# A change to a kernel

A Trainium2 kernel in raw Bass. Each change is traced through the code before it is run; then its result is given, and at the end why.

## The inputs

From the reference program:

~~~python
D_MODEL = 1024
BATCH = 1
SEQ = 1024
DEPTH = 2
N_EVEN = (DEPTH + 1) // 2
N_ODD = DEPTH // 2
MLA_HEADS = 8
MLA_NOPE = 64
MLA_ROPE = 32
MLA_V = 64
MLA_Q_RANK = 256
MLA_KV_RANK = 128
MLA_COLS = MLA_Q_RANK + MLA_KV_RANK + MLA_ROPE
MLA_SCALE = (MLA_NOPE + MLA_ROPE) ** -0.5
Q_BLOCK = 128
GDN_HEADS = 8
GDN_DK = 64
GDN_DV = 64
GDN_CONV = 4
GDN_CHUNK = 64
GDN_QKV = GDN_HEADS * (2 * GDN_DK + GDN_DV)
GDN_COLS = GDN_QKV + 2 * GDN_HEADS + GDN_HEADS * GDN_DV
HY_IN = MLA_COLS + GDN_COLS
HY_MIX = MLA_HEADS * MLA_V + GDN_HEADS * GDN_DV
RET_HEADS = 8
RET_DK = D_MODEL // RET_HEADS
RET_DV = 2 * D_MODEL // RET_HEADS
RET_CHUNK = 128
RET_IN = RET_HEADS * (2 * RET_DK + 2 * RET_DV)
RET_MIX = RET_HEADS * RET_DV
N_GROUPS = 4
EXPERTS_PER_GROUP = 8
N_EXPERTS = N_GROUPS * EXPERTS_PER_GROUP
TOP_K_IN_GROUP = 2
EXPERT_FF = 512
MOE_BLOCK = 128
ROPE_BASE = 10000.0
LN_EPS = 1e-5
RMS_EPS = 1e-6
DEEPNORM_ALPHA = (2.0 * DEPTH) ** 0.25
N_MOD = 6
~~~

The reference program's inputs, by name, type and shape:

~~~text
x: float32 [1, 1024, 1024]
c: float32 [1, 1024]
positions: int32 [1, 1024]
ada_w: float32 [2, 1024, 6144]
ada_b: float32 [2, 6144]
ln_mix_g: float32 [2, 1024]
ln_mix_b: float32 [2, 1024]
ln_ffn_g: float32 [2, 1024]
ln_ffn_b: float32 [2, 1024]
hy_w_in: float32 [1, 1024, 2480]
mla_q_norm: float32 [1, 256]
mla_w_uq: float32 [1, 256, 768]
mla_kv_norm: float32 [1, 128]
mla_w_ukv: float32 [1, 128, 1024]
gdn_conv_w: float32 [1, 4, 1536]
gdn_a_log: float32 [1, 8]
gdn_dt_bias: float32 [1, 8]
gdn_norm: float32 [1, 64]
hy_w_out: float32 [1, 1024, 1024]
ret_w_in: float32 [1, 1024, 6144]
ret_gn_g: float32 [1, 2048]
ret_gn_b: float32 [1, 2048]
ret_w_out: float32 [1, 2048, 1024]
moe_w_group: float32 [2, 1024, 4]
moe_b_group: float32 [2, 4]
moe_w_expert: float32 [2, 1024, 32]
moe_b_expert: float32 [2, 32]
moe_w_gate: float32 [2, 32, 1024, 512]
moe_w_up: float32 [2, 32, 1024, 512]
moe_w_down: float32 [2, 32, 512, 1024]
~~~

## The kernel

This version passes the check below. Parts that the changes do not touch are left out, as marked.

~~~python
import math
from contextlib import ExitStack
import numpy as np
import concourse.bass as bass
from concourse import mybir
from concourse.alu_op_type import AluOpType as ALU
P = 128
D = 1024
T = 1024
NT = T // P
KD = D // P
DEPTH = 2
NMOD = 6
# ... lines 14 to 17 left out
HEADS = 8
# ... lines 19 to 23 left out
CONV = 4
QKV = HEADS * 3 * GD
CT = QKV // P
HY_IN = MLA_COLS + QKV + 2 * HEADS + HEADS * GD
RDK, RDV = 128, 256
# ... lines 29 to 49 left out
class Chain:
    def __init__(self, eng, sem, base=0):
        self.eng, self.sem, self.base, self.n = eng, sem, base, 0
    def mark(self, ins):
        ins.then_inc(self.sem, 1)
        self.n += 1
    def do(self, ins):
        self.mark(ins)
        self.eng.wait_ge(self.sem, self.base + self.n)
class Program:
    def __init__(self, nc, io):
        self.nc, self.io = nc, io
        self.keep = ExitStack()
        self.stages, self.left, self.cleared = 0, [], []
    def sb(self, ctx, name, shape, dt=F32):
        return ctx.enter_context(self.nc.sbuf_tensor(name, shape, dt))
    def ps(self, ctx, name, shape, dt=F32):
        return ctx.enter_context(self.nc.psum_tensor(name, shape, dt))
    def sems(self, ctx, tag, *names):
        while self.cleared and self.cleared[0][0] < self.stages:
            for h in self.cleared.pop(0)[1]:
                self.nc.release_semaphore(h)
        got = [self.nc.alloc_semaphore(f"{tag}_{n}") for n in names]
        ctx.callback(self.left.extend, got)
        return got
    def columns(self, t):
        return self.hT[:, :, t * P:(t + 1) * P]
    def keep_warm(self, pe, bank, n):
        for _ in range(n):
            pe.matmul(bank, self.ident[:, :], self.cos[:, :, :].rearrange("p t f -> p (t f)"), start=True, stop=True,
                      skip_group_check=True)
# ... lines 81 to 91 left out
        return ctx.enter_context(self.nc.Block(no_gpsimd_drain=True))
def ada_panel(io, v, kk):
    layer, m = v // NMOD, v % NMOD
    return io["ada_w"][layer, kk * P:(kk + 1) * P, m * D:(m + 1) * D]
def constants(g, x, hw):
    nc, io = g.nc, g.io
    k = g.keep
    g.ident = g.sb(k, "ident", [P, P])
    g.ones = g.sb(k, "ones", [P, P])
    g.upto = g.sb(k, "upto", [P, P])
    g.before = g.sb(k, "before", [P, P])
    g.future = g.sb(k, "future", [P, P])
    g.futureT = g.sb(k, "futureT", [P, P])
    g.cos = g.sb(k, "cos", [P, NT, NFREQ])
# ... lines 106 to 111 stand in the diff
    g.iota = g.sb(k, "iota", [P, P])
    g.tok = g.sb(k, "tok", [P, 2, NT])
    g.low_half = g.sb(k, "low_half", [P, 1])
    g.quarter = g.sb(k, "quarter", [P, 1])
    NV = DEPTH * NMOD * KD
    with ExitStack() as ctx:
        iota_i = g.sb(ctx, "iota_i", [P, P], I32)
        tok_i = g.sb(ctx, "tok_i", [P, NT], I32)
# ... lines 120 to 126 stand in the diff
        ang = g.sb(ctx, "ang", [P, NT, NFREQ])
        turn = g.sb(ctx, "turn", [P, NT, NFREQ])
        turn_i = g.sb(ctx, "turn_i", [P, NT, NFREQ], I32)
        wada = g.sb(ctx, "wada", [P, FIRST, KD, D])
        part = g.sb(ctx, "part", [P, D])
        pv = g.ps(ctx, "pv", [P, 512])
        pm = g.ps(ctx, "pm", [P, 512])
        (vec_in, pos_in, consts, posf, angs, rope_arg, ropes, turned, colsok, cactok, added, freqs, parts,
         weighed) = g.sems(
            ctx, "c", "vec_in", "pos_in", "consts", "posf", "angs", "rope_arg", "ropes", "turned", "colsok", "cactok",
            "added", "freqs", "parts", "weighed")
        w_in = g.sems(ctx, "c", *[f"w_in{i}" for i in range(FIRST * KD)])
        block = g.stage(ctx)
        @block.sync
        def _(sp):
            sp.dma_start(rows[NV:NV + KD, :], io["c"].rearrange("b (k p) -> (b k) p", p=P)).then_inc(vec_in, 16)
            sp.dma_start(rows[0:NV, :], io["ada_b"].rearrange("l (n p) -> (l n) p", p=P)).then_inc(vec_in, 16)
# ... lines 144 to 150 stand in the diff
            for t in range(NT):
                sp.dma_start(g.xin[:, t, :], x[t * P:(t + 1) * P, :]).then_inc(g.x_in, 16)
            hw.loads(sp, io)
        @block.gpsimd
        def _(pool):
            with nc.allow_non_contiguous_dma(reason="1024 positions, once"):
                pool.dma_start(pos_i[:, :], io["positions"].rearrange("b (t p) -> p (b t)", p=P)).then_inc(pos_in, 16)
            ch = Chain(pool, consts)
# ... lines 159 to 180 left out
            ch.mark(pool.tensor_scalar(g.tok[:, 1, :], g.tok[:, 0, :], float(T), None, ALU.add))
            ch.do(pool.tensor_scalar(g.low_half[:, :], g.tok[:, 0, 0:1], P // 2 + 0.5, None, ALU.is_gt))
            ch.mark(pool.tensor_scalar(g.quarter[:, :], g.tok[:, 0, 0:1], REST + 0.5, None, ALU.is_gt))
            ch.do(pool.tensor_scalar(last[:, :], g.tok[:, 0, 0:1], CAP + 0.5, None, ALU.is_gt))
            ch.do(pool.tensor_tensor(g.quarter[:, :], g.quarter[:, :], g.low_half[:, :], ALU.add))
            ch.do(pool.tensor_tensor(g.quarter[:, :], g.quarter[:, :], last[:, :], ALU.add))
# ... lines 187 to 196 stand in the diff
                for n in range(KD):
                    mm = pe.matmul(pm[:, n:n + 1], wada[:, 0, kk, n * P:(n + 1) * P], g.cact[:, kk:kk + 1],
                                   start=(kk == 0 and n == 0), stop=(kk == KD - 1), skip_group_check=True)
            mm.then_inc(weighed, 1)
            pe.wait_ge(parts, KD)
            for n in range(KD):
                mm = pe.matmul(pm[:, KD + n:KD + n + 1], part[:, n * P:(n + 1) * P], g.ones[:, 0:1],
                               start=True, stop=True, skip_group_check=True)
# ... lines 205 to 207 left out
        C2 = float(np.float32(TWO_PI - C1))
        C3 = float(TWO_PI - C1 - C2)
        @block.vector
# ... lines 211 to 217 stand in the diff
            dve.wait_ge(freqs, NFREQ)
            for t in range(NT):
                ch.mark(dve.tensor_scalar(ang[:, t, :], freq[:, :], pos[:, t:t + 1], None, ALU.mult))
# ... lines 221 to 233 left out
            ch = Chain(dve, parts)
            for kk in range(KD):
                dve.wait_ge(w_in[KD + kk], 16)
                if kk == 0:
                    ch.do(dve.tensor_scalar(part[:, :], wada[:, 1, kk, :], g.cact[:, kk:kk + 1], None, ALU.mult))
                else:
                    ch.do(dve.scalar_tensor_tensor(out=part[:, :], in0=wada[:, 1, kk, :],
# ... lines 241 to 247 stand in the diff
            dve.wait_ge(added, 1)
            dve.tensor_scalar(g.mod[:, 0, 1, :], g.mod[:, 0, 1, :], 1.0, None, ALU.add).then_inc(added, 1)
        @block.scalar
        def _(act):
            act.wait_ge(colsok, 1)
            act.activation(g.cact[:, :], g.cols[:, NV:NV + KD], ACT.Silu).then_inc(cactok, 1)
            for n, table in enumerate((g.sin, g.cos)):
                act.wait_ge(rope_arg, n + 1)
                act.activation(table[:, :, :], table[:, :, :], ACT.Sin).then_inc(ropes, 1)
# ... lines 257 to 267 stand in the diff
                pe.wait_ge(out, t)
            for j in range(4):
                kk = 4 * half + j
                mm = pe.transpose(self.pt[half][:, j * P:(j + 1) * P], z[:, kk * P:(kk + 1) * P], self.g.ident[:, :])
# ... lines 272 to 277 stand in the diff
        ins.then_inc(self.act_out, 1)
    def vector(self, dve, t, out):
        dve.wait_ge(self.turned, 2 * t + 2)
        for kk in range(4, 8):
            ins = dve.tensor_scalar(out[:, kk, :], self.pt[1][:, (kk - 4) * P:(kk - 3) * P],
                                    self.scale[:, kk:kk + 1], self.shift[:, kk:kk + 1], ALU.mult, ALU.add)
        ins.then_inc(self.dve_out, 1)
# ... lines 285 to 302 left out
def bc(ap, shape):
    return ap.to_broadcast(list(shape))
class GatedDelta:
    def __init__(self, g, ctx):
        sb = lambda name, shape: g.sb(ctx, "gd_" + name, shape)
        self.qkvT = sb("qkvT", [P, CT, T])
        self.beta = sb("beta", [P, NT, HEADS])
        self.gcol = sb("gcol", [P, NT, HEADS])
        self.ek = sb("ek", [P, NT, HEADS])
        self.egs = sb("egs", [P, NT, HEADS // 2])
        self.rows_dram = g.nc.dram_tensor("gd_rows", [NT * HEADS, P], F32).ap()
        self.inv_dram = [[g.nc.dram_tensor(f"gd_inv{k}{u}", [P, HEADS * 64], F32).ap() for u in range(2)] for k in range(2)]
        self.low_dram = [g.nc.dram_tensor(f"gd_low{u}", [64, 256], F32).ap() for u in range(2)]
class ConvolveWeights:
    def __init__(self, g, ctx):
        self.w = [ctx.enter_context(g.nc.sbuf_tensor(f"gc_w{u}", [P, KD, P], F32, side="right")) for u in range(2)]
        self.w_in = g.sems(ctx, "gc", "w_in0", "w_in1")
        self.cols = g.io["hy_w_in"][0].rearrange("(k p) n -> p k n", p=P)[:, :, MLA_COLS:MLA_COLS + QKV]
    def load(self, sp, m):
        sp.dma_start(self.w[m % 2][:, :, :], self.cols[:, :, m * P:(m + 1) * P]).then_inc(self.w_in[m % 2], 16)
def gdn_convolve(g, o, d, cw):
    nc, io = g.nc, g.io
    H = HEADS
    NQK = 2 * H * GD // P
    with ExitStack() as ctx:
# ... lines 328 to 330 left out
        rn = [g.sb(ctx, f"gc_rn{u}", [P, T]) for u in range(2)]
# ... lines 332 to 338 left out
        rows = g.sb(ctx, "gc_rows", [NT * H, P])
# ... lines 340 to 346 left out
        added, weighed, modded, modone, ffn_turned, ffn_kept = g.sems(
            ctx, "gc", "added", "weighed", "modded", "modone", "ffn_turned", "ffn_kept")
        land_in = g.sems(ctx, "gc", *[f"land_in{i}" for i in range(LAND)])
# ... lines 350 to 352 left out
        (proj, taps, made, squared, ssd, lnd, rnd, normed, vec_in, pre_a, pre_b, pre_c, lad, cums, colsd, lastd, ekd, egd,
         turned, rowsd, rows_out, gained, blanked, cleared) = g.sems(
            ctx, "gc", *"proj taps made squared ssd lnd rnd normed vec_in pre_a pre_b pre_c lad cums colsd lastd ekd egd "
            "turned rowsd rows_out gained blanked cleared".split())
        convd = g.sems(ctx, "gc", "convd0", "convd1")
        silud = g.sems(ctx, "gc", "silud0", "silud1")
# ... lines 359 to 361 left out
        def _(sp):
            sp.dma_start(dtb[:, :], io["gdn_dt_bias"].partition_broadcast(P)).then_inc(vec_in, 16)
            sp.dma_start(alog[:, :], io["gdn_a_log"].partition_broadcast(P)).then_inc(vec_in, 16)
# ... lines 365 to 401 left out
        def _(pe):
            def sums(m):
# ... lines 404 to 442 left out
        def _(dve):
# ... lines 444 to 463 left out
            def conv(m):
# ... lines 465 to 471 left out
                for back in range(1, CONV):
                    ins = dve.scalar_tensor_tensor(out=a[:, back:], in0=x[:, 0:T - back],
# ... lines 474 to 556 left out
class HybridWeights:
    def __init__(self, g, ctx):
        self.NA = MLA_COLS + 2 * HEADS
        right = lambda name, n: ctx.enter_context(g.nc.sbuf_tensor("hi_" + name, [P, KD, n], F32, side="right"))
        self.wa, self.wg = right("wa", self.NA), right("wg", HEADS * GD)
        self.w_in, self.gate_w_in = g.sems(ctx, "hi", "w_in", "gate_w_in")
# ... lines 563 to 569 left out
def hybrid_inputs(g, o, hw):
    nc, io = g.nc, g.io
# ... lines 572 to 574 left out
    with ExitStack() as ctx:
# ... lines 576 to 580 left out
        sums = [latT[:, i, :] for i in range(2)]
# ... lines 582 to 688 left out
        def _(act):
# ... lines 690 to 702 left out
            for n, (part, half) in enumerate(GROUPS):
                act.wait_ge(latTd, n + 1)
                gain = g.qnorm[:, part:part + 1] if part < 2 else g.kvnorm
                act.activation(latT[:, part, half * 512:(half + 1) * 512], pa[n % 2][:, :], ACT.Copy,
                               scale=gain).then_inc(latTok, 1)
# ... lines 708 to 714 left out
        def _(dve):
# ... lines 716 to 761 left out
            for t in range(NT):
                dve.wait_ge(qd, t + 1)
                for c0, heads in ((0, range(0, 5)), (512, range(5, 8))):
# ... lines 765 to 769 left out
                    last = Chain(dve, qrope, ch.n)
# ... lines 771 to 774 left out
def attention(g, o, cw):
    nc, io = g.nc, g.io
# ... lines 777 to 783 left out
    halves = [ITEMS[n][1] // 4 + 1 for n in range(NI)]
    halves_before = [sum(halves[:n]) for n in range(NI + 1)]
    with ExitStack() as ctx:
# ... lines 787 to 800 left out
        (krok, prepd, kept, qfirst, scored, maxed, probs, turned, pTok, pv, invd, normed, mixd) = g.sems(
            ctx, "at", "krok", "prepd", "kept", "qfirst", "scored", "maxed", "probs", "turned", "pTok",
            "pv", "invd", "normed", "mixd")
# ... lines 804 to 881 left out
        def _(act):
            def keep(m, j):
                bank = piece_bank(m, j)
                act.wait_ge(prepd, m * PIECES + j + 1)
                if j < 2:
                    cols = slice(j * 512, (j + 1) * 512)
# ... lines 888 to 893 left out
            def exps(n):
# ... lines 895 to 898 left out
                act.activation(p[n % 2][:, 0:(i + 1) * P], sc[n % 2][:, 0:(i + 1) * P], ACT.Exp,
                               bias=nmax[:, n:n + 1], scale=1.0, accum_out=tot[:, n:n + 1]).then_inc(probs, 1)
# ... lines 901 to 962 left out
def delta_rule(g, o, d):
# ... lines 964 to 966 left out
    with ExitStack() as ctx:
        sb = lambda name, shape, dt=F32: g.sb(ctx, "dr_" + name, shape, dt)
# ... lines 969 to 985 left out
        bank = [g.ps(ctx, f"dr_b{i}", [P, 512]) for i in range(8)]
# ... lines 987 to 989 left out
        S = dict(zip(names, g.sems(ctx, "dr", *names)))
# ... lines 991 to 995 left out
        col = lambda ap, n: bc(ap.unsqueeze(2), [n, H, 64])
# ... lines 997 to 999 left out
        def part(h):
# ... lines 1001 to 1129 left out
        def _(pe):
# ... lines 1131 to 1178 left out
            def tokens(b):
# ... lines 1180 to 1191 left out
            def solved_values(r):
                wait("xd", 2 * r + 2)
                wait("s12d", r + 1)
                for h in range(H):
                    for i in range(2):
                        q = slice(64 * i, 64 * i + 64)
                        mm = pe.matmul(bank[7][q, h * GD:(h + 1) * GD], SF[r % 2][:, h, q], x[:, h, :], start=True, stop=True,
                                       skip_group_check=True)
# ... lines 1200 to 1336 left out
        def _(dve):
# ... lines 1338 to 1368 left out
            def key_products(b):
# ... lines 1370 to 1375 left out
                for i in range(2):
                    for m in range(H // 2):
                        h = 2 * m + i
                        ins = dve.scalar_tensor_tensor(out=LT[b % 3][:, h, :], in0=bank[4 + i][:, m * C:(m + 1) * C],
# ... lines 1380 to 1382 left out
            def carried(r):
                wait("kvm", r + 1)
                for m in range(H // 2):
                    ins = dve.scalar_tensor_tensor(out=state[:, m, :], in0=state[:, m, :], scalar=d.egs[:, r, m:m + 1],
# ... lines 1387 to 1401 left out
            def output_norm(r):
# ... lines 1403 to 1406 left out
                for i in range(2):
                    for m in range(H // 2):
                        h = 2 * m + i
                        ins = dve.scalar_tensor_tensor(out=y[r % 2][:, h, :], in0=bank[1 + 2 * i][:, m * GD:(m + 1) * GD],
                                                       scalar=ors[:, h:h + 1], in1=gate[:, h, :], op0=ALU.mult, op1=ALU.mult)
                    ins.then_inc(S["yd"], 1)
            def differences(c):
                dve.wait_ge(grow_in[c % 2], 16 * (c // 2 + 1))
                for h in range(H):
                    ins = dve.scalar_tensor_tensor(out=dec[c % 2][:, h, :], in0=dec[c % 2][:, h, :],
# ... lines 1417 to 1446 left out
class Hybrid:
    def __init__(self, g, ctx):
        self.mixT = g.sb(ctx, "mixT0", [P, KD, T])
        self.ab = g.sb(ctx, "gdn_ab", [P, NT, 2 * HEADS])
        self.gate = g.sb(ctx, "gdn_gate", [P, NT, HEADS * GD])
        self.ffn_rows = g.sb(ctx, "ffn1_rows", [2 * KD, P])
        self.ffn_dram = g.nc.dram_tensor("ffn1_rows_dram", [2, D], F32).ap()
        self.ffn_out, self.ffn_in = g.sems(ctx, "ffn1", "out", "in")
# ... lines 1455 to 1457 left out
    def attention_inputs(self, g, ctx):
        self.latT = g.sb(ctx, "latT", [P, 3, T])
        self.wk = g.sb(ctx, "at_wk", [P, HEADS, NOPE])
        self.wk_in, = g.sems(ctx, "at", "wk_in")
# ... lines 1462 to 1464 left out
class ResidualNorm:
    def __init__(self, g, ctx, tag, x_dram, out_dram, layer, gate, gain, bias, NX, NZ, turn):
        self.NX, self.NZ, self.turn = NX, NZ, turn
        self.g, self.x_dram, self.out_dram = g, x_dram, out_dram
        self.gain_row, self.bias_row = gain, bias
        self.gate = g.mod[:, layer, gate, :]
        sb = lambda name, shape: g.sb(ctx, f"{tag}_{name}", shape)
        self.gate_b = sb("gate_b", [P, D])
        self.gain_b = sb("gain_b", [P, D])
        self.bias_b = sb("bias_b", [P, D])
# ... lines 1475 to 1485 stand in the diff
    def load_rows(self, sp):
        sp.dma_start(self.gain_b[:, :], self.gain_row.partition_broadcast(P)).then_inc(self.S["rows"], 16)
        sp.dma_start(self.bias_b[:, :], self.bias_row.partition_broadcast(P)).then_inc(self.S["rows"], 16)
    def load_x(self, sp, t):
        if t >= self.NX:
            sp.wait_ge(self.S["zsum"], t - self.NX + 1)
# ... lines 1492 to 1498 stand in the diff
        for t in range(NT + 3):
            if t < NT:
                self.load_x(sp, t)
# ... lines 1502 to 1505 left out
        for i in range(self.NZ):
            sp.wait_ge(self.stored[i], 16 * len(range(i, NT, self.NZ)))
    def gate_diag(self, dve):
        for kk in range(KD):
            dve.tensor_scalar(self.diag[:, kk, :], self.g.ident[:, :], self.gate[:, kk:kk + 1], None, ALU.mult)\
                .then_inc(self.S["diagd"], 1)
    def gate_rows(self, pe, banks):
        pe.wait_ge(self.S["diagd"], KD)
        for half in range(2):
            mm = pe.matmul(banks[:, half * 512:(half + 1) * 512], self.g.ones[:, :],
                           self.diag[:, 4 * half:4 * half + 4, :], start=True, stop=True)
        mm.then_inc(self.S["gated"], 1)
    def gate_copy(self, act, banks):
# ... lines 1519 to 1532 stand in the diff
            dve.wait_ge(S["gatec"], 1)
        if t >= self.NZ:
            dve.wait_ge(self.stored[t % self.NZ], 16 * (t // self.NZ))
            dve.wait_ge(self.turn.turned, 2 * (t - self.NZ + 1))
        dve.tensor_tensor(z[:, :], y, self.gate_b[:, :], ALU.mult).then_inc(S["zmul"], 1)
        dve.wait_ge(S["zmul"], t + 1)
        dve.wait_ge(self.x_in[t % self.NX], 16 * (t // self.NX + 1))
        dve.scalar_tensor_tensor(out=z[:, :], in0=self.x[t % self.NX][:, :], scalar=ALPHA, in1=z[:, :], op0=ALU.mult,
# ... lines 1541 to 1549 stand in the diff
        S, r = self.S, self.rstd[:, t:t + 1]
        dve.wait_ge(S["rooted"], t + 1)
        dve.reciprocal(r, r).then_inc(S["rstdd"], 1)
# ... lines 1553 to 1584 stand in the diff
        self.g, self.io, self.layer = g, g.io, layer
        right = lambda name, shape: ctx.enter_context(g.nc.sbuf_tensor(f"{tag}_{name}", shape, F32, side="right"))
        self.w, self.bias = right("w", [P, KD, self.N]), right("bias", [P, self.N])
        self.L = right("L", [P, NT, self.N])
        self.w_in, self.b_in, self.sums, self.copied, self.back, self.done = g.sems(
            ctx, tag, "w_in", "b_in", "sums", "copied", "back", "done")
    def loads(self, sp):
        io, layer = self.io, self.layer
        sp.dma_start(self.bias[:, 0:NG], io["moe_b_group"][layer].partition_broadcast(P)).then_inc(self.b_in, 16)
        sp.dma_start(self.bias[:, NG:self.N], io["moe_b_expert"][layer].partition_broadcast(P)).then_inc(self.b_in, 16)
        with self.g.nc.allow_non_contiguous_dma(reason="the group logits' weights, 16 bytes a row"):
            sp.dma_start(self.w[:, :, 0:NG], io["moe_w_group"][layer].rearrange("(k p) n -> p k n", p=P))\
# ... lines 1597 to 1643 stand in the diff
            return mixT[:, kk, t * P:(t + 1) * P] if mix_dram is None else tiles[:, t, kk, :]
        @block.sync
        def _(sp):
# ... lines 1647 to 1655 left out
        def _(pe):
# ... lines 1657 to 1659 left out
            for t in range(NT):
                if t == 2:
                    pe.wait_ge(rn.S["gatec"], 1)
                if t >= 3:
                    pe.wait_ge(rn.S["zmul"], t - 2)
                if mix_dram is not None:
                    pe.wait_ge(tile_in[t], 16)
                for kk in range(nk):
                    for half in range(2):
                        if t == 0 and half == 0 and kk % 4 == 0:
                            pe.wait_ge(w_in[kk // 4], 16)
                        mm = pe.matmul(py[t % 3][:, half * 512:(half + 1) * 512], rows_of(kk, t),
                                       ws[:, kk, half * 512:(half + 1) * 512], start=(kk == 0), stop=(kk == nk - 1))
                mm.then_inc(proj, 1)
# ... lines 1674 to 1693 stand in the diff
            if mix_dram is not None:
                act.wait_ge(w_in[nk // 4 - 1], 16)
# ... lines 1696 to 1705 stand in the diff
                rn.pool(pool, t)
class RetentionWeights:
    def __init__(self, g, ctx):
        self.w = [ctx.enter_context(g.nc.sbuf_tensor(f"ret_w{u}", [P, KD, 2 * RDK + 2 * RDV], F32, side="right"))
                  for u in range(2)]
        self.w_in = g.sems(ctx, "ret", "w_in0", "w_in1")
        w_dram = g.io["ret_w_in"][0].rearrange("(k p) n -> p k n", p=P)
        self.parts = []
        at = off = 0
        for width in (RDK, RDK, RDV, RDV):
            cols = w_dram[:, :, at:at + HEADS * width].rearrange("p k (h n) -> p k h n", n=width)
            self.parts.append((off, width, cols))
            at += HEADS * width
            off += width
    def load(self, sp, h):
        for off, width, cols in self.parts:
            sp.dma_start(self.w[h % 2][:, :, off:off + width], cols[:, :, h, :]).then_inc(self.w_in[h % 2], 16)
# ... lines 1723 to 1725 left out
def retention(g, mix_dram, rw):
    nc, io = g.nc, g.io
# ... lines 1728 to 1736 left out
    with ExitStack() as ctx:
        sb = lambda name, shape, dt=F32: g.sb(ctx, f"ret_{name}", shape, dt)
# ... lines 1739 to 1741 left out
        gain = sb("gain", [P, HEADS, RDV])
        bias = sb("bias", [P, HEADS, RDV])
        place_i = sb("place_i", [P, 1], I32)
        place = sb("place", [P, 1])
# ... lines 1746 to 1759 left out
        stats = [sb(f"stats{i}", [P, 6]) for i in range(2)]
        mv = [sb(f"mv{i}", [P, 2]) for i in range(2)]
# ... lines 1762 to 1769 left out
        S = dict(zip(names, g.sems(ctx, "ret", *names)))
        stored = g.sems(ctx, "ret", *[f"stored{i}" for i in range(4)])
        block = g.stage(ctx)
        before = lambda s: max(s, 0)
        after = lambda s: s + 1
        def left(p, upper):
            return g.hT[:, KH:KD, (2 * p + upper) * P:(2 * p + upper + 1) * P]
        def first(p, upper):
# ... lines 1778 to 1830 left out
                pool.tensor_tensor(zb, zb, gain[:, h, :], ALU.mult).then_inc(S["gained"], 1)
                pool.wait_ge(S["gained"], 3 * s + 1)
                pool.tensor_tensor(zb, zb, bias[:, h, :], ALU.add).then_inc(S["gained"], 1)
                pool.wait_ge(S["gained"], 3 * s + 2)
                pool.wait_ge(S["gated"], after(s))
                pool.tensor_tensor(zb, zb, proj[s % 4][:, G0:W], ALU.mult).then_inc(S["gained"], 1)
# ... lines 1837 to 1956 left out
        def _(act):
# ... lines 1958 to 1964 left out
            def take(s):
# ... lines 1966 to 1975 left out
                for i in range(2):
                    ins = act.activation(qk[s % 2][:, i, :], src[:, i * RDK:(i + 1) * RDK], ACT.Copy,
                                         scale=decay[:, i, h:h + 1])
# ... lines 1979 to 2123 left out
class Routing:
    def __init__(self, g, ctx, tag):
        self.weight = g.sb(ctx, f"{tag}_weight", [P, NT, 2])
        self.gate = g.sb(ctx, f"{tag}_gate", [P, D // 2])
        self.gate4 = g.sb(ctx, f"{tag}_gate4", [P, D // 4])
        self.xg = [g.sb(ctx, f"{tag}_xg{u}", [P, D]) for u in range(UNIT)]
        self.x_in = g.sems(ctx, tag, *[f"x_in{u}" for u in range(UNIT)])
        self.dest = g.sb(ctx, f"{tag}_dest", [P, 2, NBLK], I32)
        self.token = g.sb(ctx, f"{tag}_token", [P, NBLK + UNIT], I32)
        self.full = g.sb(ctx, f"{tag}_full", [1, NBLK], I32)
        self.expert = g.sb(ctx, f"{tag}_expert", [1, NBLK], I32)
        self.used = g.sb(ctx, f"{tag}_used", [1, 2], I32)
def route(g, tag, r, layer, ew, L, x_dram):
    nc, io = g.nc, g.io
    BIG = 99.0
    NH = 4
    with ExitStack() as ctx:
        sb = lambda name, shape, dt=F32: g.sb(ctx, f"{tag}_{name}", shape, dt)
# ... lines 2142 to 2144 left out
        diag = sb("diag", [P, KD, P])
        gm, gs, gi, m1, m2, ex, tw = (sb(n, [P, NT]) for n in "gm gs gi m1 m2 ex tw".split())
        first = sb("first", [P, 2, NT])
# ... lines 2148 to 2177 left out
        S = dict(zip(names, g.sems(ctx, tag, *names)))
# ... lines 2179 to 2200 left out
        def _(pe):
# ... lines 2202 to 2223 left out
            for c in range(2):
                pe.matmul(pl[c * LOW:(c + 1) * LOW, 0:NBLK], g.ident[:, 0:LOW], pairf[:, :], start=True, stop=True,
                          skip_group_check=True)
# ... lines 2227 to 2317 left out
            dve.tensor_copy(pairT[:, :], pkT[:, :]).then_inc(S["copied"], 1)
# ... lines 2319 to 2326 left out
            dve.tensor_copy(r.token[:, :], tokf[:, :]).then_inc(S["tokens"], 1)
# ... lines 2328 to 2337 left out
class ExpertWeights:
    def __init__(self, g, ctx, tag, layer):
        io = g.io
        self.gu = [g.sb(ctx, f"{tag}_gu{u}", [P, 2, KD, FF]) for u in range(UNIT)]
        self.d = [g.sb(ctx, f"{tag}_d{u}", [P, FF // P, D]) for u in range(UNIT)]
        self.gu_in = g.sems(ctx, tag, *[f"gu_in{u}" for u in range(UNIT)])
        self.d_in = g.sems(ctx, tag, *[f"d_in{u}" for u in range(UNIT)])
        self.gate_w = io["moe_w_gate"][layer].rearrange("e (p k) f -> e p k f", p=P)
        self.up_w = io["moe_w_up"][layer].rearrange("e (p k) f -> e p k f", p=P)
        self.down_w = io["moe_w_down"][layer].rearrange("e (h p j) n -> e h p j n", p=P, j=2)
# ... lines 2348 to 2365 left out
def experts(g, tag, r, ew, x_dram, y_dram, layer):
    nc, io = g.nc, g.io
# ... lines 2368 to 2370 left out
    shift, scale = g.ffn_mod[:, layer, 0, :], g.ffn_mod[:, layer, 1, :]
    with ExitStack() as ctx:
        sb = lambda name, shape, dt=F32: g.sb(ctx, f"{tag}_{name}", shape, dt)
# ... lines 2374 to 2388 left out
        S = dict(zip(names, g.sems(ctx, tag, *names)))
# ... lines 2390 to 2447 left out
        def _(pool):
# ... lines 2449 to 2467 left out
            halves = y_dram.rearrange("r (c n) -> (r c) n", c=2)
# ... lines 2469 to 2506 left out
        def _(pe):
# ... lines 2508 to 2534 left out
            def hid_turn(n):
# ... lines 2536 to 2540 left out
                for j in range(2):
                    for c in range(2):
                        part = slice(c * 64, (c + 1) * 64)
                        mm = pe.matmul(ph[part, 4 * LOW + j * 2 * REST:4 * LOW + (j + 1) * 2 * REST],
                                       hid[1][part, j:FQ:2], g.ident[part, part], start=True, stop=True,
                                       skip_group_check=True)
                mm.then_inc(S["ht"], 1)
            def down_low(u):
                for k in range(KF):
                    for h in range(2):
                        mm = pe.matmul(pd[0][h * LOW:(h + 1) * LOW, :], hidT_low[:, k % 2, k // 2, :],
                                       ew.d[u][:, k, h * DH:(h + 1) * DH], start=(k == 0), stop=(k == KF - 1),
                                       skip_group_check=True)
# ... lines 2554 to 2705 left out
def combine(g, tag, r, y_dram, x_dram, out_dram, layer, ahead=None):
    nc, io = g.nc, g.io
    NR, NB = 4, 3
    with ExitStack() as ctx:
        sb = lambda name, shape: g.sb(ctx, f"{tag}_{name}", shape)
        gain_b, bias_b = sb("gain_b", [P, D]), sb("bias_b", [P, D])
        x = [sb(f"x{b}", [P, D]) for b in range(NR)]
        rows = [[sb(f"r{k}_{b}", [P, D]) for b in range(NR)] for k in range(2)]
# ... lines 2714 to 2716 left out
        stats = sb("stats", [P, NT, 2, 6])
        mv, rstd, nmr = sb("mv", [P, NT, 2]), sb("rstd", [P, NT]), sb("nmr", [P, NT])
        py = [g.ps(ctx, f"{tag}_py{i}", [P, D]) for i in range(NB)]
        turn = Turn(g, ctx, f"{tag}t", layer + 1, 0) if ahead else None
        names = "vec_in weighed summed stat moments rooted rstdd nmrd normed gained done".split()
        S = dict(zip(names, g.sems(ctx, tag, *names)))
# ... lines 2723 to 2778 left out
                    dve.tensor_scalar(rstd[:, t:t + 1], mv[:, t, 1:2], LN_EPS, None, ALU.add).then_inc(S["moments"], 1)
# ... lines 2780 to 2792 left out
                    dve.tensor_tensor(z[t % NR][:, :], z[t % NR][:, :], gain_b[:, :], ALU.mult).then_inc(S["gained"], 1)
# ... lines 2794 to 2817 left out
                pool.tensor_tensor(z[t % NR][:, :], z[t % NR][:, :], bias_b[:, :], ALU.add).then_inc(S["done"], 1)
# ... lines 2819 to 2822 left out
def moe(g, tag, x_dram, out_dram, layer, logits, router, following=None):
# ... lines 2824 to 2834 left out
    g.hT = ctx.enter_context(g.nc.sbuf_tensor(f"hT_{tag}", [P, KD, T], F32, side="right"))
# ... lines 2836 to 2895 left out
    arrays, io = {}, {}
# ... lines 2897 to 2899 left out
        io[name] = nc.dram_tensor(f"in_{name}_dram", a.shape, _mybir.dt.from_np(a.dtype), kind="ExternalInput").ap()
# ... lines 2901 to 2904 left out
~~~

## The check

Each version is built for the chip and then run in the instruction-level simulator with its race detector on. The run must end, and the outputs must be finite and agree with the reference within bounds. A version can fail by a data race, a semaphore race, a deadlock, NaN or inf, wrong values, a read of memory that it has not written, or a refusal by the build. The simulator fills memory that was never written with NaN and refuses most reads of bytes that still belong to an earlier tile.

## Change 1, to the kernel above

~~~diff
--- before.py
+++ after.py
@@ -106,6 +106,7 @@
     g.sin = g.sb(k, "sin", [P, NT, NFREQ])
     g.cols = g.sb(k, "cols", [P, P])
     g.convw = g.sb(k, "convw", [P, CONV, CT])
+    g.ln = g.sb(k, "ln", [P, 6, KD])
     g.mod = g.sb(k, "mod", [P, DEPTH, NMOD, KD])
     g.ffn_mod = g.sb(k, "ffn_mod", [P, DEPTH, 2, KD])
     g.cact = g.sb(k, "cact", [P, KD])
@@ -120,7 +121,8 @@
         last = g.sb(ctx, "last_quarter", [P, 1])
         counted, = g.sems(ctx, "c", "counted")
         rows = g.sb(ctx, "rows", [P, P])
-        crow = g.sb(ctx, "crow", [CONV * CT, P])
+        NC = CONV * CT
+        crow = g.sb(ctx, "crow", [NC + 6 * KD, P])
         pos_i = g.sb(ctx, "pos_i", [P, NT], I32)
         pos = g.sb(ctx, "pos", [P, NT])
         freq = g.sb(ctx, "freq", [P, NFREQ])
@@ -144,7 +146,13 @@
             sp.dma_start(rows[NV + KD:NV + KD + 2, :],
                          io["mla_q_norm"].rearrange("a (k p) -> (a k) p", p=P)).then_inc(vec_in, 16)
             sp.dma_start(rows[NV + KD + 2:NV + KD + 3, :], io["mla_kv_norm"]).then_inc(vec_in, 16)
-            sp.dma_start(crow[:, :], io["gdn_conv_w"].rearrange("a j (m p) -> (a j m) p", p=P)).then_inc(vec_in, 16)
+            sp.dma_start(crow[0:NC, :], io["gdn_conv_w"].rearrange("a j (m p) -> (a j m) p", p=P)).then_inc(vec_in, 16)
+            for n, name in enumerate(("ln_mix_g", "ln_mix_b")):
+                sp.dma_start(crow[NC + 2 * n * KD:NC + (2 * n + 2) * KD, :],
+                             io[name].rearrange("l (k p) -> (l k) p", p=P)).then_inc(vec_in, 16)
+            for n, name in enumerate(("ln_ffn_g", "ln_ffn_b")):
+                sp.dma_start(crow[NC + (4 + n) * KD:NC + (5 + n) * KD, :],
+                             io[name][0:1].rearrange("l (k p) -> (l k) p", p=P)).then_inc(vec_in, 16)
             for kk in range(KD):
                 for v in range(FIRST):
                     sp.dma_start(wada[:, v, kk, :], ada_panel(io, v, kk)).then_inc(w_in[v * KD + kk], 16)
@@ -187,10 +195,10 @@
         @block.tensor
         def _(pe):
             pe.wait_ge(consts, 9)
-            pe.wait_ge(vec_in, 5 * 16)
+            pe.wait_ge(vec_in, 9 * 16)
             pe.transpose(pv[:, 0:NV + KD + 3], rows[0:NV + KD + 3, :], g.ident[0:NV + KD + 3, 0:NV + KD + 3])\
                 .then_inc(turned, 1)
-            pe.transpose(pv[:, P:P + CONV * CT], crow[:, :], g.ident[0:CONV * CT, 0:CONV * CT]).then_inc(turned, 1)
+            pe.transpose(pv[:, P:P + NC + 6 * KD], crow[:, :], g.ident[0:NC + 6 * KD, 0:NC + 6 * KD]).then_inc(turned, 1)
             pe.wait_ge(cactok, 1)
             for kk in range(KD):
                 pe.wait_ge(w_in[kk], 16)
@@ -211,7 +219,8 @@
         def _(dve):
             dve.wait_ge(turned, 2)
             dve.tensor_copy(g.cols[:, 0:NV + KD + 3], pv[:, 0:NV + KD + 3]).then_inc(colsok, 1)
-            dve.tensor_copy(g.convw[:, :, :], pv[:, P:P + CONV * CT]).then_inc(colsok, 1)
+            dve.tensor_copy(g.convw[:, :, :], pv[:, P:P + NC]).then_inc(colsok, 1)
+            dve.tensor_copy(g.ln[:, :, :], pv[:, P + NC:P + NC + 6 * KD]).then_inc(colsok, 1)
             dve.wait_ge(pos_in, 16)
             ch = Chain(dve, angs)
             ch.do(dve.tensor_copy(pos[:, :], pos_i[:, :]))
@@ -241,7 +250,7 @@
                                                    scalar=g.cact[:, kk:kk + 1], in1=part[:, :],
                                                    op0=ALU.mult, op1=ALU.add))
             dve.wait_ge(weighed, FIRST)
-            dve.wait_ge(colsok, 2)
+            dve.wait_ge(colsok, 3)
             mod_flat = g.mod[:, :, :, :].rearrange("p l m k -> p (l m k)")
             dve.tensor_tensor(mod_flat[:, 0:FIRST * KD], pm[:, 0:FIRST * KD], g.cols[:, 0:FIRST * KD], ALU.add)\
                 .then_inc(added, 1)
@@ -257,11 +266,23 @@
     g.qnorm = g.cols[:, NV + KD:NV + KD + 2]
     g.kvnorm = g.cols[:, NV + KD + 2:NV + KD + 3]
 class Turn:
-    def __init__(self, g, ctx, tag, layer, which):
-        self.g = g
+    def __init__(self, g, ctx, tag, layer, which, norm=None):
+        self.g, self.norm = g, norm
         self.pt = [g.ps(ctx, f"{tag}_pt{i}", [P, 512]) for i in range(2)]
         self.turned, self.act_out, self.dve_out = g.sems(ctx, tag, "turned", "act_out", "dve_out")
         self.shift, self.scale = g.mod[:, layer, 3 * which, :], g.mod[:, layer, 3 * which + 1, :]
+        if norm:
+            self.plain = self.shift, self.scale
+            self.folded, = g.sems(ctx, tag, "folded")
+            self.scale = g.sb(ctx, f"{tag}_scale", [P, KD])[:, :]
+            self.shift = g.sb(ctx, f"{tag}_shift", [P, KD])[:, :]
+    def fold(self, dve):
+        shift, scale = self.plain
+        gain, bias = (self.g.ln[:, n, :] for n in self.norm)
+        ch = Chain(dve, self.folded)
+        ch.mark(dve.tensor_tensor(self.scale, gain, scale, ALU.mult))
+        ch.do(dve.tensor_tensor(self.shift, bias, scale, ALU.mult))
+        ch.do(dve.tensor_tensor(self.shift, self.shift, shift, ALU.add))
     def tensor(self, pe, t, z):
         for half, out in enumerate((self.act_out, self.dve_out)):
             if t:
@@ -272,6 +293,8 @@
             mm.then_inc(self.turned, 1)
     def scalar(self, act, t, out):
         act.wait_ge(self.turned, 2 * t + 1)
+        if self.norm and t == 0:
+            act.wait_ge(self.folded, 3)
         for kk in range(4):
             ins = act.activation(out[:, kk, :], self.pt[0][:, kk * P:(kk + 1) * P], ACT.Identity,
                                  bias=self.shift[:, kk:kk + 1], scale=self.scale[:, kk:kk + 1])
@@ -1475,11 +1498,11 @@
         self.diag = sb("diag", [P, KD, P])
         self.x = [sb(f"x{i}", [P, D]) for i in range(self.NX)]
         self.z = [sb(f"z{i}", [P, D]) for i in range(self.NZ)]
-        self.stats = sb("stats", [P, NT, 2, 6])
+        self.stats = sb("stats", [P, 2, 2, 6])
         self.mv = sb("mv", [P, NT, 2])
         self.rstd = sb("rstd", [P, NT])
         self.nmr = sb("nmr", [P, NT])
-        names = "rows diagd gated gatec zmul zsum stat moments rooted rstdd nmrd normed gained done".split()
+        names = "rows diagd gated gatec zmul zsum stat moments rooted rstdd nmrd normed gained gained_right done".split()
         self.S = dict(zip(names, g.sems(ctx, tag, *names)))
         self.x_in = g.sems(ctx, tag, *[f"x_in{i}" for i in range(self.NX)])
         self.stored = g.sems(ctx, tag, *[f"stored{i}" for i in range(self.NZ)])
@@ -1492,7 +1515,7 @@
         sp.dma_start(self.x[t % self.NX][:, :], self.x_dram[t * P:(t + 1) * P, :])\
             .then_inc(self.x_in[t % self.NX], 16)
     def store(self, sp, t):
-        sp.wait_ge(self.S["done"], t + 1)
+        sp.wait_ge(self.S["done"], t + 1 if t < NT - 1 else NT + 1)
         sp.dma_start(self.out_dram[t * P:(t + 1) * P, :], self.z[t % self.NZ][:, :])\
             .then_inc(self.stored[t % self.NZ], 16)
     def traffic(self, sp):
@@ -1519,14 +1542,15 @@
         act.wait_ge(self.S["gated"], 1)
         act.copy(self.gate_b[:, :], banks[:, :]).then_inc(self.S["gatec"], 1)
     def vector(self, dve, ready, y):
+        self.turn.fold(dve)
         for t in range(NT):
             dve.wait_ge(ready, t + 1)
             self.sum_and_moments(dve, t, y[t % len(y)][:, :])
             self.inverse_root(dve, t)
-            self.apply_gain(dve, t)
             if t:
                 self.turn.vector(dve, t - 1, self.g.columns(t - 1))
         self.turn.vector(dve, NT - 1, self.g.columns(NT - 1))
+        self.finish_rows(dve, NT - 1, slice(512, D), 32)
     def sum_and_moments(self, dve, t, y):
         S, z = self.S, self.z[t % self.NZ]
         if t == 0:
@@ -1541,9 +1565,9 @@
                                  op1=ALU.add).then_inc(S["zsum"], 1)
         dve.wait_ge(S["zsum"], t + 1)
         for half in range(2):
-            dve.bn_stats(self.stats[:, t, half, :], z[:, half * 512:(half + 1) * 512]).then_inc(S["stat"], 1)
+            dve.bn_stats(self.stats[:, t % 2, half, :], z[:, half * 512:(half + 1) * 512]).then_inc(S["stat"], 1)
         dve.wait_ge(S["stat"], 2 * t + 2)
-        dve.bn_aggr(self.mv[:, t, :], self.stats[:, t, :, :].rearrange("p a b -> p (a b)")).then_inc(S["moments"], 1)
+        dve.bn_aggr(self.mv[:, t, :], self.stats[:, t % 2, :, :].rearrange("p a b -> p (a b)")).then_inc(S["moments"], 1)
         dve.wait_ge(S["moments"], 2 * t + 1)
         dve.tensor_scalar(self.rstd[:, t:t + 1], self.mv[:, t, 1:2], LN_EPS, None, ALU.add).then_inc(S["moments"], 1)
     def inverse_root(self, dve, t):
@@ -1553,32 +1577,31 @@
         dve.wait_ge(S["rstdd"], t + 1)
         dve.scalar_tensor_tensor(out=self.nmr[:, t:t + 1], in0=self.mv[:, t, 0:1], scalar=-1.0, in1=r,
                                  op0=ALU.mult, op1=ALU.mult).then_inc(S["nmrd"], 1)
-    def apply_gain(self, dve, t):
+    def finish_rows(self, eng, t, cols, loaded):
         S, z = self.S, self.z[t % self.NZ]
-        if t == 0:
-            dve.wait_ge(S["rows"], 32)
-        dve.wait_ge(S["normed"], t + 1)
-        dve.tensor_tensor(z[:, :], z[:, :], self.gain_b[:, :], ALU.mult).then_inc(S["gained"], 1)
+        if loaded:
+            eng.wait_ge(S["rows"], loaded)
+        eng.wait_ge(self.turn.turned, 2 * t + 2)
+        done = S["gained" if cols.start == 0 else "gained_right"]
+        eng.tensor_tensor(z[:, cols], z[:, cols], self.gain_b[:, cols], ALU.mult).then_inc(done, 1)
+        eng.wait_ge(done, t + 1 if cols.start == 0 else 1)
+        eng.tensor_tensor(z[:, cols], z[:, cols], self.bias_b[:, cols], ALU.add).then_inc(S["done"], 1)
     def scalar(self, act):
         S = self.S
         for t in range(NT):
             z = self.z[t % self.NZ]
+            if t:
+                self.turn.scalar(act, t - 1, self.g.columns(t - 1))
             act.wait_ge(S["moments"], 2 * t + 2)
             act.activation(self.rstd[:, t:t + 1], self.rstd[:, t:t + 1], ACT.Sqrt).then_inc(S["rooted"], 1)
             act.wait_ge(S["nmrd"], t + 1)
             act.activation(z[:, :], z[:, :], ACT.Identity, bias=self.nmr[:, t:t + 1],
                            scale=self.rstd[:, t:t + 1]).then_inc(S["normed"], 1)
-            if t:
-                self.turn.scalar(act, t - 1, self.g.columns(t - 1))
     def tensor(self, pe, t):
-        pe.wait_ge(self.S["done"], t + 1)
+        pe.wait_ge(self.S["normed"], t + 1)
         self.turn.tensor(pe, t, self.z[t % self.NZ])
     def pool(self, pool, t):
-        S, z = self.S, self.z[t % self.NZ]
-        if t == 0:
-            pool.wait_ge(S["rows"], 32)
-        pool.wait_ge(S["gained"], t + 1)
-        pool.tensor_tensor(z[:, :], z[:, :], self.bias_b[:, :], ALU.add).then_inc(S["done"], 1)
+        self.finish_rows(pool, t, slice(0, D if t < NT - 1 else 512), 0 if t else 32)
 class Router:
     N = NG + NE
     def __init__(self, g, ctx, tag, layer):
@@ -1597,47 +1620,63 @@
                 .then_inc(self.w_in, 16)
             sp.dma_start(self.w[:, :, NG:self.N], io["moe_w_expert"][layer].rearrange("(k p) n -> p k n", p=P))\
                 .then_inc(self.w_in, 16)
-    def sum_tiles(self, pe, bank, first, last, turn):
-        if first == 0:
+    BATCHES = ((0, 2), (4, 1), (6, 1))
+    def place(self, t):
+        for n, (first, count) in enumerate(self.BATCHES):
+            if first <= t < first + 2 * count:
+                h, i = divmod(t - first, count)
+                return 64 * h, (sum(c for _, c in self.BATCHES[:n]) + i) * P
+    def sum_batch(self, pe, n, bank, turn):
+        first, count = self.BATCHES[n]
+        if n == 0:
             pe.wait_ge(self.w_in, 32)
-        pe.wait_ge(turn.act_out, last)
-        pe.wait_ge(turn.dve_out, last)
-        cols = slice(first * P, last * P)
+        pe.wait_ge(turn.act_out, first + 2 * count)
+        pe.wait_ge(turn.dve_out, first + 2 * count)
         for kk in range(KD):
-            mm = pe.matmul(bank[0:self.N, cols], self.w[:, kk, :], self.g.hT[:, kk, cols], start=(kk == 0), stop=(kk == KD - 1))
+            for h in range(2):
+                row, col = self.place(first + h * count)
+                tokens = slice((first + h * count) * P, (first + (h + 1) * count) * P)
+                mm = pe.matmul(bank[row:row + self.N, col:col + count * P], self.w[:, kk, :], self.g.hT[:, kk, tokens],
+                               start=(kk == 0), stop=(kk == KD - 1), skip_group_check=True)
         mm.then_inc(self.sums, 1)
-    def copy_tiles(self, act, n, out, bank, first, last):
-        cols = slice(first * P, last * P)
-        act.wait_ge(self.sums, n)
-        act.copy(out[:, cols], bank[0:self.N, cols]).then_inc(self.copied, 1)
-    def turn_tiles(self, pe, n, bank, rows, first, last):
-        pe.wait_ge(self.copied, min(n, 3))
-        for t in range(first, last):
-            mm = pe.transpose(bank[:, t * self.N:(t + 1) * self.N], rows[:, t * P:(t + 1) * P],
-                              self.g.ident[0:self.N, 0:self.N])
+    def copy_half(self, eng, copy, n, h, rows, bank):
+        first, count = self.BATCHES[n]
+        row, col = self.place(first + h * count)
+        part, cols = slice(row, row + self.N), slice(col, col + count * P)
+        eng.wait_ge(self.sums, n + 1)
+        copy(rows[part, cols], bank[part, cols]).then_inc(self.copied, 1)
+    def turn_batch(self, pe, n, bank, rows):
+        first, count = self.BATCHES[n]
+        pe.wait_ge(self.copied, 2 * n + 2)
+        for t in range(first, first + 2 * count):
+            row, col = self.place(t)
+            part = slice(row, row + self.N)
+            mm = pe.matmul(bank[:, t * self.N:(t + 1) * self.N], rows[part, col:col + P], self.g.ident[part, part],
+                           start=True, stop=True, skip_group_check=True)
         mm.then_inc(self.back, 1)
-    def add_bias(self, dve, bank):
+    def add_bias(self, dve, bank, batches, first, last):
         dve.wait_ge(self.b_in, 32)
-        dve.wait_ge(self.back, 3)
-        dve.tensor_tensor(self.L[:, :, :], bank[:, 0:NT * self.N].rearrange("p (t n) -> p t n", n=self.N),
-                          bc(self.bias[:, :].unsqueeze(1), [P, NT, self.N]), ALU.add).then_inc(self.done, 1)
+        dve.wait_ge(self.back, batches)
+        dve.tensor_tensor(self.L[:, first:last, :],
+                          bank[:, first * self.N:last * self.N].rearrange("p (t n) -> p t n", n=self.N),
+                          bc(self.bias[:, :].unsqueeze(1), [P, last - first, self.N]), ALU.add).then_inc(self.done, 1)
 def mix_out(g, tag, mixT, nk, w, x_dram, out_dram, layer, router, mix_dram=None):
     nc, io = g.nc, g.io
     with ExitStack() as ctx:
         if mix_dram is not None:
             tiles = g.sb(ctx, f"{tag}_tiles", [P, NT, nk, P])
             tile_in = g.sems(ctx, tag, *[f"tile_in{t}" for t in range(NT)])
-        turn = Turn(g, ctx, f"{tag}t", layer, 1)
+        turn = Turn(g, ctx, f"{tag}t", layer, 1, norm=(layer, 2 + layer))
         rn = ResidualNorm(g, ctx, tag, x_dram, out_dram, layer, 2, io["ln_mix_g"][layer], io["ln_mix_b"][layer],
                           NX=16 // nk + 1, NZ=16 // nk + 2, turn=turn)
         ws = g.sb(ctx, f"{tag}_w", [P, nk, D])
         py = [g.ps(ctx, f"{tag}_py{i}", [P, D]) for i in range(3)]
-        logit_rows = rn.diag[0:router.N, :, :].rearrange("n k p -> n (k p)")
+        logit_rows = rn.diag[:, :, :].rearrange("n k p -> n (k p)")
         proj, = g.sems(ctx, tag, "proj")
         w_in = g.sems(ctx, tag, *[f"w_in{i}" for i in range(nk // 4)])
         block = g.stage(ctx)
         wr = w.rearrange("(k p) n -> p k n", p=P)
-        early, late = py[2], py[0]
+        early, late, back = py[2], py[0], py[1]
         def load_tile(eng, t):
             eng.dma_start(tiles[:, t, :, :].rearrange("p k c -> p (k c)"), mix_dram[t]).then_inc(tile_in[t], 16)
         def rows_of(kk, t):
@@ -1674,20 +1713,21 @@
                 if t:
                     rn.tensor(pe, t - 1)
             pe.wait_ge(rn.S["zmul"], NT - 2)
-            router.sum_tiles(pe, early, 0, 4, rn.turn)
-            router.sum_tiles(pe, early, 4, NT - 2, rn.turn)
+            router.sum_batch(pe, 0, early, rn.turn)
+            router.sum_batch(pe, 1, early, rn.turn)
             rn.tensor(pe, NT - 1)
-            pe.wait_ge(rn.S["zmul"], NT - 1)
-            router.sum_tiles(pe, late, NT - 2, NT - 1, rn.turn)
-            router.turn_tiles(pe, 1, py[0], logit_rows, 0, 4)
-            router.turn_tiles(pe, 2, py[0], logit_rows, 4, NT - 2)
-            router.sum_tiles(pe, late, NT - 1, NT, rn.turn)
-            router.turn_tiles(pe, 4, py[0], logit_rows, NT - 2, NT)
+            pe.wait_ge(rn.S["zmul"], NT)
+            router.turn_batch(pe, 0, back, logit_rows)
+            router.turn_batch(pe, 1, back, logit_rows)
+            router.sum_batch(pe, 2, late, rn.turn)
+            router.turn_batch(pe, 2, back, logit_rows)
         @block.vector
         def _(dve):
             rn.gate_diag(dve)
             rn.vector(dve, proj, py)
-            router.add_bias(dve, py[0])
+            router.add_bias(dve, back, 2, 0, NT - 2)
+            router.copy_half(dve, dve.tensor_copy, 2, 1, logit_rows, late)
+            router.add_bias(dve, back, 3, NT - 2, NT)
         @block.scalar
         def _(act):
             rn.gate_copy(act, py[2])
@@ -1696,10 +1736,11 @@
                 for t in range(2, NT):
                     load_tile(act, t)
             rn.scalar(act)
-            router.copy_tiles(act, 1, logit_rows, early, 0, 4)
-            router.copy_tiles(act, 2, logit_rows, early, 4, NT - 2)
+            for n in range(2):
+                for h in range(2):
+                    router.copy_half(act, act.copy, n, h, logit_rows, early)
             rn.turn.scalar(act, NT - 1, g.columns(NT - 1))
-            router.copy_tiles(act, 4, logit_rows, late, NT - 2, NT)
+            router.copy_half(act, act.copy, 2, 0, logit_rows, late)
         @block.gpsimd
         def _(pool):
             for t in range(NT):
~~~

### Trace

1. The hunks, in order.
- constants: new `g.ln` [128,6,8]. `crow` grows from 48 to 96 rows, four more DMAs increment `vec_in`, the second transpose into `pv` is wider, and a third copy increments `colsok`.
- Turn: optional `norm`, new [128,8] `scale` and `shift`, semaphore `folded`, method `fold`, and an ACT wait.
- ResidualNorm: `stats` has 2 slots in place of 8. New semaphore `gained_right`. `store` waits for another value of `done`. The gain and bias move to `finish_rows`, on Pool, with DVE taking the right half of tile 7. PE transposes after `normed`.
- Router: batches (0,2), (4,1), (6,1), placed at partitions 0 and 64 and packed into 512 columns. Copies are split over ACT and DVE, and the bias is added in two parts.
- mix_out: `logit_rows` covers all of `rn.diag`; `back` is py[1].

2. Are the constants counted and indexed correctly? QKV is 8·3·64 = 1536, so CT = 12 and NC = 48. The `ln_mix` gains and biases fill rows 48..63 and 64..79, and the `ln_ffn` ones fill 80..87 and 88..95. The five old loads plus four give 9·16 = 144, which `pe.wait_ge(vec_in, 9 * 16)` takes. The transposed columns are 128..223, inside one 512-column bank. `g.ln` index `layer` is the mix gain and `2 + layer` the mix bias, as `norm=(layer, 2 + layer)` says. DVE waits for `turned` 2 before any copy and makes three `colsok` increments, matching 3.

3. Does folding keep the arithmetic? (zn·gain + bias)·scale + shift equals zn·(gain·scale) + (bias·scale + shift). In `fold`, `ch.mark` makes n = 1, the next `do` waits for 2, and the last waits for 3. So `self.shift` is read only after its write is complete, DVE goes on only with both written, and ACT waits for `folded` 3. The `fold` names are set in `__init__` under `if norm`, and `mix_out` passes it.

4. Space: `g.ln` adds 192 bytes per partition, the folded pair 64, and `stats` gives back 6·12·4 = 288, so mix_out itself shrinks by 32 before padding. Totals of other stages are not shown. Slot t%2 of `stats` is rewritten two tiles later, after DVE has waited on `moments` for the earlier `bn_aggr`.

5. Can Pool overwrite `z` before PE has read it? Tile 0: PE waits `normed` 1 and transposes, `turned` becomes 2, and `eng.wait_ge(self.turn.turned, 2 * t + 2)` releases Pool. Tile 7 needs 16 on both Pool and DVE, which then touch disjoint columns. Reuse of `z` waits on `stored` and on `turned`. The removed `done` wait of PE is replaced by `normed`, which is what the transpose now needs.

6. Who increments `done`? Pool does, once for each of tiles 0..7. DVE does too, once, in `self.finish_rows(dve, NT - 1, slice(512, D), 32)`, whose last line is `.then_inc(S["done"], 1)`. The total is 9, so the last store's NT + 1 = 9 is sound. The earlier stores wait for t + 1, which assumes that the first seven increments are Pool's.

7. Is DVE's increment ordered after Pool's tile 6? Its waits are `rows` 32, `turned` 16 and its own `gained_right` 1. `turned` 16 comes from PE, which waits for `normed` 8 and the turn outputs, not for Pool. The nearest link to Pool is the slot reuse: for tile 7, DVE waits for the store of tile 7 − NZ. With nk = 8, NZ = 4 and that is tile 3; with nk = 16, NZ = 3 and that is tile 4. Tiles 5 and 6 on Pool are therefore unordered with DVE's increment in both calls.

8. Worked case, store of tile 6: `sp.wait_ge(self.S["done"], 7)`. Pool has finished tiles 0..5, so `done` = 6, and is still adding the bias to tile 6. DVE finishes the right half of tile 7 and makes it 7. The store may then read `z[6 % NZ]` while Pool writes it. Even where Pool is quicker in one run, two engines' unordered increments can each meet this wait. Store 5, waiting for 6, has the same weakness. Before the change Pool was the only incrementer, so the count named the tile. No printed line closes this.

9. Does `copied` share the weakness? ACT makes four increments for batches 0 and 1, and ACT and DVE one each for batch 2. DVE's waits for `sums` 3, which PE raises only after `turn_batch(1)` has passed `copied` 4. The final wait, 6, needs all. This shared count is ordered.

10. Do the Router's shapes hold? N = 36. Tiles 0,1 lie at row 0, columns 0..255, and 2,3 at row 64. Tiles 4 and 5 use columns 256..383, and 6 and 7 use 384..511. Rows 64..99 start at a legal quadrant, and each half's `start` clears only its own quadrants. The transposing matmul uses `ident[part, part]` with operands on the same partitions. Indices cover all eight tiles once.

11. Do engines meet in a bank? Batches 0 and 1 both use the first 2 KiB bank of `early`. ACT's copy of batch 0 waits only for `sums` 1, while PE continues with batch 1 in the same bank and quadrants at other columns. The former split put tiles 4 and 5 in the next bank. The Trainium skill's PSUM page says disjoint columns of one bank still collide. Nothing orders the pair; whether they overlap depends on ACT reaching its copy, after the norm of tile 7, before batch 1 ends. This is a second fault, of the data-race kind. In `back`, batch 2 is written only after DVE's later copy has raised `copied`, behind the first `add_bias` on the strict FIFO queue.

12. Weighing: both faults are left open by the printed lines. The `done` ambiguity is structural, in both calls of mix_out and on every schedule. The bank meeting in `early` needs a timing overlap, though a likely one that would come earlier in the run. The forecast is a semaphore race on `done`, with the bank conflict as the nearest alternative.

Verdict before the run: it fails with a semaphore race (chance of passing: 8 in 100).

### Result

The version failed with a data race.

~~~text
PsumBankConflict: PSUM bank conflict (core 0): Activation READ(mo0_py2) and the earlier PE WRITE(mo0_py2) both use PSUM bank 6, partitions 0-31, and nothing orders them: the earlier instruction is PE instruction #3235 and engine Activation is only synchronized with PE instructions through #3220.
Prior Instruction I-8312 :  PE Matmult out=[dt.float32@mo0_py2_set+256:[[1024, 36], [1, 128]]] in=[dt.float32@hT_ffn0_set+7680:[[8192, 128], [1, 128]], dt.float32@f0l_w_set+252:[[288, 128], [1, 36]]] start_tensor_calc=False stop_tensor_calc=True tile_size=(128, 64) tile_position=(0, 0) 
Current Instruction I-8633 : ACT TensorCopy wait:S[f0l_sums]>=1 out=[dt.float32@mo0_diag_set:[[1024, 36], [1, 256]]] in=[dt.float32@mo0_py2_set:[[1024, 36], [1, 256]]]  update:S[f0l_copied]++1
~~~

## Trying a fix

Step 11 found it: ACT's batch 0 read, after `f0l_sums` 1, meets PE #3235, batch 1's write at +256 in bank 6; ACT knows PE through #3220. Both copies must wait for `sums` 2. Also mended: row-tile writes sharing `back`, and steps 7 and 8's `done`.

~~~diff
--- before.py
+++ after.py
@@ -1516,5 +1516,7 @@
             .then_inc(self.x_in[t % self.NX], 16)
     def store(self, sp, t):
-        sp.wait_ge(self.S["done"], t + 1 if t < NT - 1 else NT + 1)
+        sp.wait_ge(self.S["done"], t + 1)
+        if t == NT - 1:
+            sp.wait_ge(self.S["gained_right"], 2)
         sp.dma_start(self.out_dram[t * P:(t + 1) * P, :], self.z[t % self.NZ][:, :])\
             .then_inc(self.stored[t % self.NZ], 16)
@@ -1586,5 +1588,6 @@
         eng.tensor_tensor(z[:, cols], z[:, cols], self.gain_b[:, cols], ALU.mult).then_inc(done, 1)
         eng.wait_ge(done, t + 1 if cols.start == 0 else 1)
-        eng.tensor_tensor(z[:, cols], z[:, cols], self.bias_b[:, cols], ALU.add).then_inc(S["done"], 1)
+        eng.tensor_tensor(z[:, cols], z[:, cols], self.bias_b[:, cols], ALU.add)\
+            .then_inc(S["done"] if cols.start == 0 else done, 1)
     def scalar(self, act):
         S = self.S
@@ -1644,18 +1647,21 @@
         row, col = self.place(first + h * count)
         part, cols = slice(row, row + self.N), slice(col, col + count * P)
-        eng.wait_ge(self.sums, n + 1)
+        eng.wait_ge(self.sums, max(n + 1, 2))
         copy(rows[part, cols], bank[part, cols]).then_inc(self.copied, 1)
     def turn_batch(self, pe, n, bank, rows):
         first, count = self.BATCHES[n]
         pe.wait_ge(self.copied, 2 * n + 2)
-        for t in range(first, first + 2 * count):
-            row, col = self.place(t)
-            part = slice(row, row + self.N)
-            mm = pe.matmul(bank[:, t * self.N:(t + 1) * self.N], rows[part, col:col + P], self.g.ident[part, part],
-                           start=True, stop=True, skip_group_check=True)
-        mm.then_inc(self.back, 1)
+        for h in range(2):
+            if n or h:
+                pe.wait_ge(self.back, 2 * n + h)
+            for t in range(first + h * count, first + (h + 1) * count):
+                row, col = self.place(t)
+                part = slice(row, row + self.N)
+                mm = pe.matmul(bank[:, t * self.N:(t + 1) * self.N], rows[part, col:col + P], self.g.ident[part, part],
+                               start=True, stop=True, skip_group_check=True)
+            mm.then_inc(self.back, 1)
     def add_bias(self, dve, bank, batches, first, last):
         dve.wait_ge(self.b_in, 32)
-        dve.wait_ge(self.back, batches)
+        dve.wait_ge(self.back, 2 * batches)
         dve.tensor_tensor(self.L[:, first:last, :],
                           bank[:, first * self.N:last * self.N].rearrange("p (t n) -> p t n", n=self.N),
~~~

ACT reads `early` only after batch 1, which PE issues before waiting for `copied`, so no cycle arises. `done` counts Pool alone, to 8; `gained_right` reaches 2, its second increment behind its own wait. `back` rises twice a batch, to 6, and `add_bias` waits for 4 and 6. The remaining risk is a left-out user of these counts, or a fault in later stages that the first stop hid. The printed lines favour passing. Chance of passing: 80 in 100.

The patched version passed the check.

The run confirms that the patched version ends cleanly in the simulator; it was not run on a chip. Making both batch 0 copies wait for `sums` 2 cures the bank conflict and gives up their overlap with batch 1. Placing batch 1 in the second bank of `early` would keep it. The `done` split and the waits on `back`, which put the two row tiles' matmuls one after the other, were not tested alone, so neither is proven needed by the run.

## Why change 1 failed

The deciding rule, in the Trainium skill's PSUM page and in the message, is per bank and quadrant: two engines' accesses there need an order even when their columns are disjoint. In the kernel before the change, `sum_tiles` put tiles 4 and 5 at columns 512 to 767, the next bank, so ACT could copy the first four tiles meanwhile.

A chip would be harmed whenever the two overlap: the skill page measures `PSUM_COLLISION` and mostly wrong data in the reader. No chip run is shown.

The trace in hindsight. Step 11 found the cause; step 12 ranked it below the `done` count. It called the bank meeting one that "needs a timing overlap", though the message objects to the missing order itself, and step 11 had already said "Nothing orders the pair".

The printed code also gave the sequence. DVE's extra `done` needs `turned` 16, so it follows `rn.tensor(pe, NT - 1)`, which PE issues after batch 1. ACT's copy comes straight after the activation that raises `normed` to 8. The bank conflict was thus likely met first.

The `done` ambiguity of steps 6 to 8 holds in the code, but no run reported it. The patched version removes it: `done` counts Pool alone, and the last store also waits for `gained_right` 2.

Step 10 passed the transposing matmuls too lightly. In `turn_batch`, operands at partitions 0 and 64 are different row tiles writing one bank of `back`, which the skill page forbids at the same time unless software synchronizes them. No run reported this either; the patched version puts a wait on `back` between them.

To carry over. When a change packs matmul outputs that used separate PSUM banks into one, check that each reader of the first output is ordered, by a wait on one side or the other, against every later matmul into that bank and quadrant. An unordered pair ranks as a fault without proof that it overlaps in time.
